# A change to a kernel

A Trainium2 kernel in Tile for eight cores. Each change is traced through the code before it is run; then its result is given, and at the end why.

## The inputs

From the reference program:

~~~python
D_MODEL = 1024
BATCH = 1
SEQ = 1024
DEPTH = 1
D_MIX = D_MODEL
GDN_HEADS = 4
GDN_HEAD_DIM = 128
GDN_WIDTH = GDN_HEADS * GDN_HEAD_DIM
POOL_WINDOWS = (2, 4, 8, 16)
POOL_GROUPS = len(POOL_WINDOWS)
POOL_WIDTH = D_MIX - GDN_WIDTH
POOL_GROUP_DIM = POOL_WIDTH // POOL_GROUPS
CONV_K = 4
CHUNK = 64
D_FF = ((8 * D_MODEL // 3 + 255) // 256) * 256
D_IN = 4 * GDN_WIDTH + 2 * GDN_HEADS + POOL_WIDTH
N_MOD = 9
EPS = 1e-6
kernel_name = "hybrid_gdn_pool_macaron_adaln"
_drawn_inputs = setup_float32
def setup_float32(seed: int = 0) -> dict:
    key = jax.random.key(0)
    ks = jax.random.split(key, 24)
    f32 = jnp.float32
    L, D = DEPTH, D_MODEL
    def nrm(k, shape, scale):
        return jax.random.normal(k, shape, f32) * scale
    def gain(k, shape):
        return 1.0 + 0.02 * jax.random.normal(k, shape, f32)
    dt = jnp.exp(jax.random.uniform(ks[11], (L, GDN_HEADS), f32, np.log(1e-3), np.log(1e-1)))
    return {
        "x": nrm(ks[0], (BATCH, SEQ, D), 1.0),
        "c": nrm(ks[1], (BATCH, D), 1.0),
        "w_ada": nrm(ks[2], (L, D, N_MOD * D), 0.5 * D ** -0.5),
        "b_ada": nrm(ks[3], (L, N_MOD * D), 0.01),
        "norm_ffn1": gain(ks[4], (L, D)),
        "ffn1_gate": nrm(ks[5], (L, D, D_FF), D ** -0.5),
        "ffn1_up": nrm(ks[6], (L, D, D_FF), D ** -0.5),
        "ffn1_down": nrm(ks[7], (L, D_FF, D), D_FF ** -0.5),
        "norm_mix": gain(ks[8], (L, D)),
        "w_in": nrm(ks[9], (L, D, D_IN), D ** -0.5),
        "conv_w": nrm(ks[10], (L, CONV_K, 3 * GDN_WIDTH), CONV_K ** -0.5),
        "a_log": jnp.log(jax.random.uniform(ks[12], (L, GDN_HEADS), f32, 1.0, 16.0)),
        "dt_bias": dt + jnp.log(-jnp.expm1(-dt)),
        "gdn_norm": gain(ks[13], (L, GDN_HEAD_DIM)),
        "pool_w": nrm(ks[14], (L, POOL_GROUPS, POOL_GROUP_DIM, POOL_GROUP_DIM), POOL_GROUP_DIM ** -0.5),
        "pool_scale": gain(ks[15], (L, POOL_WIDTH)),
        "w_out": nrm(ks[16], (L, D_MIX, D), D_MIX ** -0.5),
        "norm_ffn2": gain(ks[17], (L, D)),
        "ffn2_gate": nrm(ks[18], (L, D, D_FF), D ** -0.5),
        "ffn2_up": nrm(ks[19], (L, D, D_FF), D ** -0.5),
        "ffn2_down": nrm(ks[20], (L, D_FF, D), D_FF ** -0.5),
        "final_norm": gain(ks[21], (D,)),
    }
def setup_float32(seed=0):
    import zlib
    import numpy as np
    out = dict(_drawn_inputs(seed))
    spreads = {}
    factors = {'b_ada': 5.518,
     'norm_ffn1': 8.0,
     'norm_mix': 8.0,
     'a_log': 2.745,
     'gdn_norm': 38.744,
     'pool_scale': 28.714,
     'norm_ffn2': 40.699,
     'final_norm': 7.84}
    for name, (base, spread) in spreads.items():
        noise = np.random.default_rng([zlib.crc32(name.encode()), seed]).standard_normal(out[name].shape)
        drawn = base * np.exp(spread * noise) if base else spread * noise
        out[name] = __import__('jax').numpy.asarray(drawn.astype(out[name].dtype))
    for name, factor in factors.items():
        out[name] = (out[name] * factor).astype(out[name].dtype)
    return out
def setup_inputs():
    return {k: jnp.asarray(v).astype(jnp.bfloat16) for k, v in setup_float32(0).items()}
~~~

## The kernel

This version passes the check below. Parts that the changes do not touch are left out, as marked.

~~~python
import itertools
import math
import concourse.bass as bass
from concourse import mybir
from concourse.libnrt import PhysicalAddress, get_dma_mask_from_physical, logical_to_physical_core_id
BF = mybir.dt.bfloat16
F32 = mybir.dt.float32
I32 = mybir.dt.int32
AF = mybir.ActivationFunctionType
ALU = mybir.AluOpType
AX = mybir.AxisListType
GROUPS = [list(range(8))]
ALL = ("core_a", "core_b", "hbm")
EPS = 1e-6
HL = 16
TE = 128 + HL
OW = 1026
SENDS = ((0, 640), (640, 896), (896, OW))
COLS = [0, 320, 640, 896, 1024]
DIAGS = [t * 12 + b + h for b in (4, 8, 0) for h in range(4) for t in range(4)]
PRE = 132
KSTEPS = [[(3 * r + c, r) for r in range(7)] + ([(21, 7)] if c == 2 else []) for c in range(3)]
def input_shard_spec():
    return {"w_ada": (None, ALL, None), "c": (None, ALL)}
def kernel(tc, ins, outs):
    nc = tc.nc
    pid = nc.partition_id()
# ... lines 28 to 38 left out
def _body(tc, nc, pid, ins, outs, cp, bp, aw, ap, wp, op, pp, pq):
    def bank(name, dtype=F32):
        return pp.tile([128, 512 if dtype == F32 else 1024], dtype, tag="bank", name=name)
    def bank2(name, dtype=F32):
        return pq.tile([128, 512 if dtype == F32 else 1024], dtype, tag="bank2", name=name)
    def H(t, h):
        return t[:, h * 128:(h + 1) * 128]
    def pv(t, n):
        return t.rearrange("p (h t) -> p h t", h=n)
    def W(name, shape, dtype, offset):
        return aw.tile(shape, dtype, name=name, offset=offset)
    def P(name, shape, dtype, offset):
        return ap.tile(shape, dtype, name=name, offset=offset)
    def exchange(out, in_, **kw):
        with tc.collective(replica_groups=GROUPS, shared_outs=[out], sems=1) as cc:
            (recv,) = cc.sems
            inc = cc.remote_dma_broadcast_einops(out, in_, remote_sem=recv, **kw)
            cc.wait_inc(recv, inc, acquire=[out])
    def dep(later, earlier, sync=True):
        tc.add_manual_dep(later.ins, earlier.ins.name, mybir.DependencyInfo(
            mybir.DependencyClass.Sync if sync else mybir.DependencyClass.NoSync, mybir.DependencyReason.DATA), reason="order")
    tab = {"load": None, "users": []}
    def table(name):
        ld = nc.scalar.preload_act_table_set(name)
        for ins_ in tab["users"]:
            dep(ld, ins_, False)
        tab["load"], tab["users"] = ld, []
    def act_t(*a, **kw):
        ins_ = nc.scalar.activation(*a, **kw)
        dep(ins_, tab["load"], False)
        tab["users"].append(ins_)
        return ins_
    loads = []
    def load(out, in_, lag=3):
        ins_ = nc.sync.dma_start(out=out, in_=in_)
        if lag and len(loads) >= lag:
            dep(ins_, loads[-lag])
        loads.append(ins_)
        return ins_
    table("natural_log_exp_and_others")
    c_sb = cp.tile([128, 1], BF, name="c_sb")
    nc.sync.dma_start(out=c_sb[:], in_=ins["c"][:].rearrange("o p -> p o"))
    xt = bp.tile([128, 8 * OW], BF, name="xt", tag="xt")[:, 0:8192].rearrange("p (i d) -> p i d", d=1024)
# ... lines 82 to 87 left out
    rowa = cp.tile([128, 128], BF, name="rowa")
    nc.sync.dma_start(out=rowa[0:72, :], in_=ins["b_ada"][0].rearrange("(a p) -> a p", p=128))
    nc.sync.dma_start(out=rowa[72:80, :], in_=ins["norm_ffn1"][0].rearrange("(a p) -> a p", p=128))
    rowb = cp.tile([32, 128], BF, name="rowb")
# ... lines 92 to 96 left out
    crow = cp.tile([48, 128], BF, name="crow")
# ... lines 98 to 102 left out
    g1 = bp.tile([128, 8, 384], BF, name="g1", tag="gw")
    u1 = bp.tile([128, 8, 384], BF, name="u1", tag="uw")
# ... lines 105 to 113 left out
    alog = cp.tile([128, 4], BF, name="alog")
    nc.sync.dma_start(out=alog[:], in_=ins["a_log"][0].partition_broadcast(128))
    dtb = cp.tile([128, 4], BF, name="dtb")
# ... lines 117 to 119 left out
    wd1 = bp.tile([128, 22, 1024], BF, name="wd1", tag="wd")
# ... lines 121 to 123 left out
    pw = bp.tile([128, 4, 128], BF, name="pw")
    load(pw[:], ins["pool_w"][0].rearrange("g i o -> i g o"))
    fnb = bp.tile([128, 1024], BF, name="fnb")
    load(fnb[:], ins["final_norm"][:].partition_broadcast(128))
    wsrc = cp.tile([128, 256], BF, name="wsrc")
    nc.gpsimd.memset(wsrc[:], 0.0)
    identf = cp.tile([128, 128], F32, name="identf")
# ... lines 131 to 133 left out
    ident = cp.tile([128, 128], BF, name="ident")
# ... lines 135 to 137 left out
    epst = cp.tile([128, 1], F32, name="epst")
    nc.vector.memset(epst[:], EPS)
    qbias = cp.tile([128, 1], F32, name="qbias")
    nc.vector.memset(qbias[:], -0.5 * math.log(128.0))
    onec = cp.tile([128, 1], F32, name="onec")
    nc.vector.memset(onec[:], 1.0)
    ones = cp.tile([128, 128], BF, name="ones")
    nc.vector.memset(ones[:], 1.0)
    ce = cp.tile([128, 1], F32, name="ce")
    nc.vector.tensor_scalar(ce[:], c_sb[:], -1.0, 80.0, op0=ALU.mult, op1=ALU.min)
    act_t(ce[:], ce[:], AF.Exp)
    nc.vector.tensor_scalar(ce[:], ce[:], 1.0, None, op0=ALU.add)
    nc.vector.reciprocal(ce[:], ce[:])
    cs = cp.tile([128, 1], BF, name="cs")
    nc.vector.tensor_tensor(cs[:], ce[:], c_sb[:], op=ALU.mult)
    modc = cp.tile([128, 72], F32, name="modc")
    vec = cp.tile([128, 101], F32, name="vec")
    def modpart(lo, hi, nm, wada, base):
        n = hi - lo
        ps = bank("ps_mod" + nm)
        for j in range(n):
            nc.tensor.matmul(ps[:, j:j + 1], lhsT=wada[:, (lo + j - base) * 128:(lo + j - base + 1) * 128], rhs=cs[:],
                             start=True, stop=True)
        part = cp.tile([128, n], F32, name="mpart" + nm)
        cpy = nc.vector.tensor_copy(part[:], ps[:, 0:n])
        every = cp.tile([128, 8, n], F32, name="mevery" + nm)
        exchange(every[:], part[:], repeat="R p f -> S p R f")
        return every, cpy
    def modsum(lo, hi, every):
        i1 = nc.vector.tensor_reduce(modc[:, lo:hi], every[:].rearrange("p r f -> p f r"), axis=AX.X, op=ALU.add)
        nc.vector.tensor_tensor(modc[:, lo:hi], modc[:, lo:hi], vec[:, lo:hi], op=ALU.add)
        return i1
    sc = cp.tile([128, 3, 8], F32, name="sc")
    def scales(i, m, v):
        nc.vector.tensor_scalar(sc[:, i], modc[:, m * 8:m * 8 + 8], 1.0, None, op0=ALU.add)
        return nc.vector.tensor_tensor(sc[:, i], sc[:, i], vec[:, v:v + 8], op=ALU.mult)
    def warm(n, after=None, bk=None):
        ps = (bk or bank)("warm")
        mm = after
        for _ in range(n):
            m1 = nc.tensor.matmul(ps[:, 0:256], lhsT=ones[:], rhs=wsrc[:], start=True, stop=True)
            if mm is not None:
                dep(m1, mm, False)
            mm = m1
        return mm
    warm(22)
    everya, cpya = modpart(0, 16, "a", wadaA, 0)
    warm(6)
    for ld in early:
        dep(ld, cpya)
    pst = bank("ps_rows", BF)
    nc.tensor.transpose(pst[:, 0:80], rowa[0:80, :], ident[0:80, 0:80])
    nc.vector.tensor_copy(vec[:, 0:80], pst[:, 0:80])
    warm(8)
    ss = cp.tile([128, 8], F32, name="ss")
    sh3 = cp.tile([128, 2, 2], F32, name="sh3")
    rs = cp.tile([128, 8], F32, name="rs")
    hT = P("hT", [128, 8, 1024], BF, 0)
    last = {}
    pgs1 = [None] * 3
    def norm_half(hf):
        for i in range(hf * 4, hf * 4 + 4):
# ... lines 200 to 205 left out
            elif i % 2 == 0:
                i1 = nc.scalar.activation(junk[:], xt[:, i], AF.Square, accum_out=ss[:, i:i + 1])
                if hf == 1:
                    dep(i1, last["a"], False)
            else:
                i1 = nc.vector.scalar_tensor_tensor(junk[:], xt[:, i], 1.0, xt[:, i], op0=ALU.mult, op1=ALU.mult,
                                                    accum_out=ss[:, i:i + 1])
                if hf == 1:
                    dep(i1, last["v"], False)
            grp = {0: {1: (0, 2), 3: (2, 4)}, 1: {7: (4, 8)}}[hf].get(i)
            if grp:
                gs = slice(*grp)
                act_t(rs[:, gs], ss[:, gs], AF.Ln, scale=1.0 / 1024, bias=epst[:])
                last["rs"] = act_t(rs[:, gs], rs[:, gs], AF.Exp, scale=-0.5)
                if grp == (2, 4):
                    modsum(0, 16, everya)
                    mods_ = scales(0, 1, 72)
                for n in range(*grp):
                    i1 = nc.vector.tensor_scalar(xt[:, n], xt[:, n], rs[:, n:n + 1], None, op0=ALU.mult)
                    if grp == (2, 4):
                        dep(i1, mods_, False)
        yield
        for k in range(8):
            if hf == 1 and k == 4:
                yield
            ps = (bank2, bank)[hf]("ps_tr", BF)
            for i in range(4):
                mm = nc.tensor.transpose(ps[:, i * 128:(i + 1) * 128], xt[:, hf * 4 + i, k * 128:(k + 1) * 128], ident[:])
                if hf == 0 and last.get("g"):
                    dep(mm, last["g"], False)
            dst = hT[:, k, hf * 512:(hf + 1) * 512]
            if k in (1, 4, 7):
                last["a"] = nc.scalar.activation(dst, ps[:, 0:512], AF.Identity, scale=sc[:, 0, k:k + 1], bias=modc[:, k:k + 1])
            else:
                last["v"] = nc.vector.tensor_scalar(dst, ps[:, 0:512], sc[:, 0, k:k + 1], modc[:, k:k + 1],
                                                    op0=ALU.mult, op1=ALU.add)
            if hf == 0:
                for kk in ([k - 2] if k >= 2 else []) + ([6, 7] if k == 7 else []):
                    for c in range(3):
                        if kk == 0:
                            pgs1[c] = bank("ps_g%d" % c)
                        m1 = nc.tensor.matmul(pgs1[c][:], lhsT=g1[:, kk, c * 128:(c + 1) * 128], rhs=hT[:, kk, 0:512],
                                              start=kk == 0, stop=kk == 7)
                        dep(m1, last["g"] if kk and last.get("g") else mm, False)
                        if c == 0:
                            dep(m1, mm, False)
                        last["g"] = m1
    for _ in norm_half(0):
        pass
    lastv = last["v"]
    def gate_up(gt, ut, rhs, width, nm, place, recvs, pgs):
        hl = width - 128
        acts = [place("act%s%d" % (nm, c), [128, 8, width], BF, 16384 + c * 16 * width) for c in range(3)]
        def gate(c, hf):
            pgs[c] = bank("ps_g%d" % c)
            for k in range(8):
                nc.tensor.matmul(pgs[c][:], lhsT=gt[:, k, c * 128:(c + 1) * 128], rhs=rhs(k, hf),
                                 start=k == 0, stop=k == 7)
        def up(c, hf):
# ... lines 265 to 269 left out
            sg = wp.tile([128, 512], BF, name="sg")
# ... lines 271 to 285 left out
        with tc.collective(replica_groups=GROUPS, shared_outs=[r_[:] for r_ in recvs], sems=3) as cc:
            sems = cc.sems
            incs = []
            for c in range(3):
# ... lines 290 to 293 left out
                if c == 1:
                    cc.wait_inc(sems[0], incs[0], acquire=[recvs[0][:]])
            cc.wait_inc(sems[1], incs[1], acquire=[recvs[1][:]])
            cc.wait_inc(sems[2], incs[2], acquire=[recvs[2][:]])
    rc1 = []
    ffn1 = gate_up(g1, u1, lambda k, hf: hT[:, k, hf * 512:(hf + 1) * 512], TE, "1", P, rc1, pgs1)
# ... lines 300 to 302 left out
    nega = cp.tile([128, 4], F32, name="nega")
# ... lines 304 to 316 left out
    cw = cp.tile([128, 48], F32, name="cw")
# ... lines 318 to 322 left out
    tri = cp.tile([128, 128], BF, name="tri")
# ... lines 324 to 328 left out
    masknb = cp.tile([128, 128], BF, name="masknb")
    nc.gpsimd.tensor_copy(masknb[:], maskn[:])
    maskt = cp.tile([128, 128], F32, name="maskt")
# ... lines 332 to 343 left out
    lmask = cp.tile([128, 7, 128], BF, name="lmask")
# ... lines 345 to 347 left out
    flagt = cp.tile([128, 8], F32, name="flagt")
    nc.vector.memset(flagt[:, 0:1], 0.0)
    nc.vector.memset(flagt[:, 1:8], 1.0)
    flag = cp.tile([128, 1], F32, name="flag")
# ... lines 352 to 354 left out
    invc = cp.tile([128, 4, 128], F32, name="invc")
    flagn = cp.tile([128, 1], F32, name="flagn")
# ... lines 357 to 367 left out
    def load_win(*cols):
        for lo_, hi_ in cols:
            for k in (0, 4):
                load(win[:, k:k + 4, lo_:hi_], winv[:, k:k + 4, lo_:hi_])
    load_win((2048, 2304), (512, 768), (768, 1024), (1024, 1280), (1280, 1536))
    next(ffn1)
    xoT = op.tile([128, 8, TE], BF, name="xoT")
    hm = cp.tile([128, 2, 8], F32, name="hm")
# ... lines 376 to 379 left out
    dw = bp.tile([128, 8 * OW], BF, name="dw", tag="xt")
# ... lines 381 to 391 left out
        ps = bank2("ps_xo", BF)
# ... lines 393 to 395 left out
    ps = bank2("ps_xh", BF)
# ... lines 397 to 401 left out
    JB = [(0, 3), (3, 6), (6, 8)]
# ... lines 403 to 410 left out
    x1T = op.tile([128, 8, TE], F32, name="x1T")
# ... lines 412 to 420 left out
    everyc = cp.tile([128, 8, 32], F32, name="everyc")
    def late_mod(after):
        n = 32
        ps = bank2("ps_modc")
        for j in range(n):
            src = wadaB1[:, j * 128:(j + 1) * 128] if j < 16 else wadaB2[:, (j - 16) * 128:(j - 15) * 128]
            mm = nc.tensor.matmul(ps[:, j:j + 1], lhsT=src, rhs=cs[:], start=True, stop=True)
            dep(mm, after, False)
            after = mm
        partc = cp.tile([128, n], F32, name="partc")
        nc.vector.tensor_copy(partc[:], ps[:, 0:n])
        exchange(everyc[:], partc[:], repeat="R p f -> S p R f")
        return after
    def norm_T(xT, w, si, shift, out, nm):
        ps = bank("ps_n" + nm)
        for j0, j1 in (JB if nm == "2" else [(0, 4), (4, 6), (6, 8)]):
            sq = wp.tile([128, 512], BF, name="sqn")
            nc.scalar.activation(sq[:, 0:(j1 - j0) * w], xT[:, j0:j1].rearrange("p j t -> p (j t)"), AF.Square)
            for j in range(j0, j1):
                mm = nc.tensor.matmul(ps[:, 0:w], lhsT=ones[:], rhs=sq[:, (j - j0) * w:(j - j0 + 1) * w], start=j == 0, stop=j == 7)
            if nm == "2" and j0 == 3:
                late_mod(mm)
        last["nm"] = mm
        warm(12 if nm == "2" else 8, mm)
        rstd = op.tile([128, TE], F32, name="rstd")
        act_t(rstd[:, 0:w], ps[:, 0:w], AF.Ln, scale=1.0 / 1024, bias=epst[:])
        act_t(rstd[:, 0:w], rstd[:, 0:w], AF.Exp, scale=-0.5)
        for q in range(4):
            tmp = P("tmpn%d" % q, [128, 2, TE], F32, (20576 if nm == "2" else 32768) + 1152 * q)
            nc.vector.tensor_tensor(tmp[:, :, 0:w], xT[:, 2 * q:2 * q + 2], rstd[:, 0:w].unsqueeze(1).to_broadcast([128, 2, w]),
                                    op=ALU.mult)
            for j in range(2 * q, 2 * q + 2):
                b_ = modc[:, shift * 8 + j:shift * 8 + j + 1]
                a_ = sc[:, si, j:j + 1]
                t_ = tmp[:, j % 2, 0:w]
                if j % 2 == 0:
                    last["na"] = nc.scalar.activation(out[:, j], t_, AF.Identity, bias=b_, scale=a_)
                    tab["users"].append(last["na"])
                elif j == 7:
                    last["nv"] = nc.vector.tensor_scalar(out[:, j], t_, a_, b_, op0=ALU.mult, op1=ALU.add)
                else:
                    nc.gpsimd.tensor_scalar(out[:, j], t_, a_, b_, op0=ALU.mult, op1=ALU.add)
    h2T = op.tile([128, 8, TE], BF, name="h2T")
    norm_T(x1T, TE, 1, 3, h2T, "2")
# ... lines 465 to 468 left out
    g2 = bp.tile([128, 8, 256], BF, name="g2", tag="gw")
    u2 = bp.tile([128, 8, 256], BF, name="u2", tag="uw")
    for m in range(8):
        load(wo[:, m], wov[:, m])
    for t_, v_ in ((g2, gv2), (u2, uv2)):
        for k in range(0, 8, 4):
            load(t_[:, k:k + 4], v_[:, k:k + 4, bass.ds(pid * 256, 256)])
    wdx = bp.tile([128, 22528], BF, name="wdx", tag="wd")
# ... lines 477 to 479 left out
    for t_, v_ in ((gl, gv2), (ul, uv2)):
# ... lines 481 to 489 left out
    ps = bank2("ps_ba")
    for k in range(8):
        nc.tensor.matmul(ps[:, 0:8], lhsT=h2T[:, k, HL:TE], rhs=win[:, k, 2048:2056], start=k == 0, stop=k == 7)
    y = cp.tile([128, 8], F32, name="y")
    nc.vector.tensor_scalar(y[:, 0:4], ps[:, 0:4], -1.0, None, op0=ALU.mult)
    nc.vector.tensor_tensor(y[:, 4:8], ps[:, 4:8], dtb[:], op=ALU.add)
    ya = cp.tile([128, 8], F32, name="ya")
# ... lines 497 to 499 left out
    sp = cp.tile([128, 8], F32, name="sp")
    nc.vector.scalar_tensor_tensor(sp[:], y[:], 0.0, ya[:], op0=ALU.max, op1=ALU.add)
    gg = cp.tile([128, 4], F32, name="gg")
    nc.vector.tensor_tensor(gg[:], sp[:, 4:8], nega[:], op=ALU.mult)
    gh = cp.tile([128, 2, 4], BF, name="gh")
    nc.vector.tensor_copy(gh[:, 0], gg[:])
    nc.vector.tensor_tensor(gh[:, 1], gg[:], gh[:, 0], op=ALU.subtract)
    ghn = cp.tile([128, 2, 4], BF, name="ghn")
    nc.vector.tensor_scalar(ghn[:], gh[:], -1.0, None, op0=ALU.mult)
    table("exp_and_others")
    beta = cp.tile([128, 4], F32, name="beta")
    act_t(beta[:], sp[:, 0:4], AF.Exp, scale=-1.0)
    pre = P("pre", [128, 12, PRE], BF, 16384)
    def run(gen):
        for _ in gen:
            pass
    def project(ch, bk, ev=None):
        ps = bk("ps_pj%d" % ch)
# ... lines 518 to 523 left out
        src = ps[:, 0:2 * PRE].rearrange("p (m t) -> p m t", t=PRE)
        i1 = nc.vector.tensor_scalar(pre[:, ch:ch + 2, 0:4], src[:, :, 0:4], flag[:], None, op0=ALU.mult)
# ... lines 526 to 530 left out
    def conv(ch, bk, dst, n):
        ps = bk("ps_cv%d" % ch)
# ... lines 533 to 538 left out
        th = wp.tile([128, 512], F32, name="ri")
# ... lines 540 to 551 left out
    ps = bank2("ps_gc")
# ... lines 553 to 556 left out
    tt = cp.tile([128, 12], F32, name="tt")
    nc.vector.tensor_copy(tt[:, 0:8], ps[:, 0:8])
    nc.vector.tensor_tensor(tt[:, 8:12], tt[:, 4:8], tt[:, 0:4], op=ALU.subtract)
    et = cp.tile([128, 12], F32, name="et")
    bege = cp.tile([128, 4], F32, name="bege")
    decn = P("decn", [128, 512], BF, 21600)
    M = P("M", [128, 512], BF, 37376)
    Lm = P("Lm", [128, 6, 512], BF, 30208)
    L6 = P("L6", [128, 512], BF, 36352)
    def LV(b):
        return L6 if b == 6 else Lm[:, b]
    kd = P("kd", [128, 4, 128], BF, 38400)
    ruw = P("ruw", [128, 4, 256], BF, 39424)
    brk2 = cp.tile([128, 4], F32, name="brk2")
    rk2 = cp.tile([128, 4], F32, name="rk2")
    ssk = cp.tile([128, 4], F32, name="ssk")
# ... lines 573 to 575 left out
    for p in range(2):
# ... lines 577 to 585 left out
        sq = wp.tile([128, 256], BF, name="sqk")
# ... lines 587 to 599 left out
    etb = cp.tile([128, 4], BF, name="etb")
    def level(b, p, eng):
        return eng.tensor_tensor(pv(LV(b)[:, p * 256:(p + 1) * 256], 2), pv(M[:, p * 256:(p + 1) * 256], 2),
                                 lmask[:, b].unsqueeze(1).to_broadcast([128, 2, 128]), op=ALU.mult)
    vchain = [None]
    def vq(ins_):
        if vchain[0] is not None:
            dep(ins_, vchain[0], False)
        vchain[0] = ins_
        return ins_
    def invert_ssk(p):
        h2 = slice(2 * p, 2 * p + 2)
        dep(vq(nc.vector.tensor_scalar(ssk[:, h2], psG[p][:, 256:258], 4.0 * EPS, None, op0=ALU.add)), actd[p])
        vq(nc.vector.reciprocal(rk2[:, h2], ssk[:, h2]))
        vq(nc.vector.tensor_tensor(brk2[:, h2], rk2[:, h2], beta[:, h2], op=ALU.mult))
    def matrix(p):
        for m in range(2):
            h = 2 * p + m
            vq(nc.vector.scalar_tensor_tensor(H(M, h), H(psG[p], m), brk2[:, h:h + 1], H(decn, h), op0=ALU.mult, op1=ALU.mult))
    psl = [None, None]
    def first(p):
        vq(level(0, p, nc.vector))
        psl[p] = bank("ps_L0", BF)
        for m in range(2):
            nc.tensor.transpose(H(psl[p], m), H(Lm[:, 0], 2 * p + m), ident[:])
    def start_dt(p):
        DT[p] = wp.tile([128, 256], BF, name="DT%d" % p)
        return vq(nc.vector.tensor_tensor(pv(DT[p][:], 2), idb, pv(psl[p][:, 0:256], 2), op=ALU.subtract))
    def start_dn(p):
        Dn[p] = wp.tile([128, 256], BF, name="Dn%d" % p)
        return vq(nc.vector.tensor_tensor(pv(Dn[p][:], 2), idb, pv(Lm[:, 0, p * 256:(p + 1) * 256], 2), op=ALU.subtract))
# ... lines 631 to 651 left out
    later = []
    def flush(n, after):
        for o_, i_, s_ in later[:n]:
            dep(nc.vector.tensor_scalar(o_, i_, s_, None, op0=ALU.mult), after, False)
        del later[:n]
# ... lines 657 to 659 left out
        ps = bank2("ps_kn", BF)
# ... lines 661 to 669 left out
    rka = cp.tile([128, 4], F32, name="rka")
    def g_values():
        rkb = cp.tile([128, 4], F32, name="rkb")
# ... lines 673 to 678 left out
        ps = bank2("ps_vn", BF)
# ... lines 680 to 688 left out
    def g_last():
        ps = bank2("ps_L6", BF)
        for h in range(4):
            mm = nc.tensor.transpose(H(ps, h), H(L6, h), ident[:])
            if h < 3:
                yield mm
        nc.vector.tensor_scalar(L6T[0:64, :].rearrange("p (h t) -> p h t", t=128)[:, :, 64:128],
                                ps[0:64, 0:512].rearrange("p (h t) -> p h t", t=128)[:, :, 64:128], -1.0, None, op0=ALU.mult)
        yield mm
# ... lines 698 to 702 left out
    def g_pool(q):
        ps = bank2("ps_p")
# ... lines 705 to 714 left out
        yield mm
    def pool_sums(q, after, sync=False):
        g0 = 2 * q
        i1 = nc.gpsimd.tensor_scalar(pT[:, g0:g0 + 2, 0:HL], pT[:, g0:g0 + 2, 0:HL], flag[:], 0.0, op0=ALU.mult, op1=ALU.add)
        dep(i1, after, sync)
        cur = pT
        lo = 0
# ... lines 722 to 738 left out
    def g_decay():
        ps = bank2("ps_dT", BF)
        for h in range(4):
            mm = nc.tensor.transpose(H(ps, h), H(decn, h), ident[:])
            if h < 3:
                yield mm
        nc.vector.tensor_tensor(pv(dect[:], 4), pv(ps[:, 0:512], 4), ident[:].unsqueeze(1).to_broadcast([128, 4, 128]), op=ALU.add)
        yield mm
    cdi = P("cdi", [128, 4, 128], BF, 23648)
    for h in range(4):
        i1 = nc.gpsimd.tensor_scalar(cdi[:, h], ident[:], et[:, 4 + h:5 + h], 0.0, op0=ALU.mult, op1=ALU.add)
        dep(i1, lastl, False)
    def side():
        yield from g_keys()
        for p in range(2):
            yield from conv(8 + 2 * p, bank2, vS[:, p * 256:(p + 1) * 256], 2)
        yield from g_pool(0)
        yield from g_last()
        yield from g_values()
        yield from g_pool(1)
        yield from project(0, bank2)
        yield from project(2, bank2)
    fill = side()
    chain = [None]
    def seq(mm):
        if chain[0] is not None:
            dep(mm, chain[0], False)
        chain[0] = mm
    def pump(n):
        for _ in range(n):
            mm = next(fill, None)
            if mm is not None:
                seq(mm)
    u = op.tile([128, 4, 128], BF, name="u")
    wn = op.tile([128, 4, 128], BF, name="wn")
    send1 = op.tile([128, 8, 192], BF, name="send1")
    s1v = send1[:].rearrange("p (h t) c -> p h t c", t=2)
    YG = op.tile([128, 2, 512], BF, name="YG")
    V = P("V", [128, 4, 128], BF, 33280)
    evac = (nc.scalar.copy, nc.vector.tensor_copy)
    def y_step(b):
# ... lines 780 to 786 left out
        for p in range(2):
            Y = wp.tile([128, 256], BF, name="Y%d" % p)
# ... lines 789 to 791 left out
    def half(t, b, odd):
        return t.rearrange("p (n two s) -> p n two s", two=2, s=1 << b)[:, :, odd, :]
    def packed(t, b):
        return t.rearrange("p (n s) -> p n s", s=1 << b)
    def dt_step(pd, p, m, Y, b, start, stop):
        o_ = packed(pd[:, m * 64:(m + 1) * 64], b)
        if p == 1:
            seq(nc.tensor.matmul(o_, lhsT=ident[:], rhs=half(H(DT[p], m), b, 1), start=start, stop=False))
        seq(nc.tensor.matmul(o_, lhsT=H(Dn[p], m), rhs=half(H(Y, m), b, 1), start=start and p == 0, stop=stop))
    def dt_new(pd, p, b):
        new = half(DT[p][:], b, 1)
        if p == 0:
            return nc.vector.tensor_tensor(new, packed(pd[:, 0:128], b), new, op=ALU.add)
        return nc.scalar.copy(new, packed(pd[:, 0:128], b))
# ... lines 806 to 831 left out
        ps = bank("ps_YG")
# ... lines 833 to 839 left out
        ps = bank("ps_V")
# ... lines 841 to 849 left out
    cc = cm.__enter__()
# ... lines 851 to 879 left out
    for mm in g_decay():
        seq(mm)
    mix = op.tile([128, 8, 128], BF, name="mix")
    gcol = cp.tile([128, 1], F32, name="gcol")
    nc.vector.tensor_scalar(gcol[:], vec[:, 100:101], 0.5, None, op0=ALU.mult)
    wps = []
    WB = [(0, 4), (4, 6), (6, 8)]
    def w_part(ms, b, after=None):
        for m in ms:
            for d in range(*WB[b]):
                mm = nc.tensor.matmul(H(wps[b], d - WB[b][0]), lhsT=wo[:, m, d * 128:(d + 1) * 128], rhs=mix[:, m],
                                      start=(d == WB[b][0] and m == 4), stop=(d == WB[b][1] - 1 and m == 3))
                if after is not None:
                    dep(mm, after, False)
                    after = mm
        return mm
# ... lines 896 to 899 left out
    def z_part(m, after, k0, n=4):
        for k in range(k0, k0 + n):
            mm = nc.tensor.matmul(H(pz, m), lhsT=win[:, k, 1536 + m * 128:1536 + (m + 1) * 128],
                                  rhs=h2T[:, k, HL:TE], start=(m == 0 and k == 0), stop=(m == 3 and k == 7))
            dep(mm, after, False)
            after = mm
        if m == 3 and k0 == 4:
            th = wp.tile([128, 512], F32, name="ri")
            act_t(th[:], pz[:], AF.Tanh, scale=0.5)
            nc.vector.scalar_tensor_tensor(zg[:], th[:], 1.0, pz[:], op0=ALU.add, op1=ALU.mult)
        return after
    def q_part(after, n):
        for h in range(4):
            if n == 0:
                mm = nc.tensor.matmul(H(psq, h), lhsT=ident[:], rhs=H(qdT, h), start=h == 0, stop=False)
            else:
                mm = nc.tensor.matmul(H(psq, h), lhsT=wn[:, h], rhs=H(inT, h), start=False, stop=h == 3)
            dep(mm, after, False)
            after = mm
        if n == 1:
            nc.vector.tensor_copy(qp[:], psq[:])
        return after
    def pool_part(after):
        ps = bank("ps_pw")
        for g in range(4):
            mm = nc.tensor.matmul(H(ps, g), lhsT=pw[:, g], rhs=pld[:, g], start=g == 0, stop=g == 3)
            dep(mm, after, False)
            after = mm
        for g in range(4):
            nc.vector.tensor_scalar(mix[:, 4 + g], H(ps, g), vec[:, 96 + g:97 + g], None, op0=ALU.mult)
        return after
    S = P("S", [128, 8, 64], BF, 30208)
# ... lines 932 to 934 left out
    c456 = P("c456", [128, 192], BF, 32128)
    cc.wait_inc(sem1, inc1, acquire=[recv1[:]])
    def RT(c):
        return recv1[:, c, 0:128]
    def RB(c):
        return recv1[:, c, 128:192]
    def apply(out, lt, rhs, add, start=True, stop=True):
        seq(nc.tensor.matmul(out, lhsT=ident[:], rhs=add, start=start, stop=False))
        seq(nc.tensor.matmul(out, lhsT=lt, rhs=rhs, start=False, stop=stop))
    def zf(m, k0):
        chain[0] = z_part(m, chain[0], k0)
    qconv = itertools.chain(*[conv(2 * p, bank2, qS[:, p * 256:(p + 1) * 256], 2) for p in range(2)])
    def qf(n):
        for _ in range(n):
            mm = next(qconv, None)
            if mm is not None:
                seq(mm)
# ... lines 952 to 958 left out
    ps = bank("ps_S")
# ... lines 960 to 962 left out
    ps = bank("ps_S")
    apply(ps[:, 0:64], RT(2), S[:, 2], RB(2))
    nc.vector.tensor_copy(S[:, 3], ps[:, 0:64])
    ps = bank("ps_C")
# ... lines 967 to 972 left out
    ps = bank("ps_S")
    apply(ps[:, 0:64], RT(3), S[:, 3], RB(3))
    dep(q0, nc.vector.tensor_copy(S[:, 4], ps[:, 0:64]), False)
    ps = bank("ps_C")
# ... lines 977 to 980 left out
    ps = bank("ps_S")
# ... lines 982 to 1016 left out
    chain[0] = pool_part(chain[0])
    cc.wait_inc(sem2, inc2, acquire=[recv2[:]])
    cm.__exit__(None, None, None)
    epsq = cp.tile([128, 1], F32, name="epsq")
    nc.vector.memset(epsq[:], 512.0 * EPS * EPS)
    og = wp.tile([128, 512], F32, name="ri")
# ... lines 1023 to 1027 left out
    for p in range(2):
# ... lines 1029 to 1036 left out
        sq[p] = wp.tile([128, 256], BF, name="sqk")
# ... lines 1038 to 1040 left out
    for p in range(2):
        pp_ = slice(p * 256, (p + 1) * 256)
        ps = bank("ps_on")
        seq(nc.tensor.matmul(ps[:, 0:256], lhsT=ones[:], rhs=sqq[:, pp_], start=True, stop=False))
        seq(nc.tensor.matmul(ps[:, 0:256], lhsT=ones[:], rhs=sq[p][:], start=False, stop=True))
        ro = P("ro%d" % p, [128, 256], F32, 39424 + 1024 * p)
        act_t(ro[:], ps[:, 0:256], AF.Ln, scale=1.0 / 128, bias=epsq[:])
        act_t(ro[:], ro[:], AF.Exp, scale=-0.5)
        nc.vector.scalar_tensor_tensor(og[:, pp_], pso[p][:, 0:256], gcol[:], zg[:, pp_], op0=ALU.mult, op1=ALU.mult)
        lastmix = nc.vector.tensor_tensor(mix[:, 2 * p:2 * p + 2].rearrange("p h t -> p (h t)"), og[:, pp_], ro[:], op=ALU.mult)
    dep(modsum(40, 72, everyc), lastmix, False)
    scales(2, 7, 88)
    oall = bp.tile([128, 8 * OW], BF, name="oall", tag="xt")[:].rearrange("p (r d) -> p r d", d=OW)
    hall = [W("hall%d" % q, [128, 8, 512], BF, 8192 * q) for q in range(2)]
    cm = tc.collective(replica_groups=GROUPS, shared_outs=[hall[0][:], hall[1][:]], sems=2)
    cc = cm.__enter__()
    mm = chain[0]
    for b in (1, 2):
        mm = w_part((4, 5, 6, 7), b, mm)
    for b in range(3):
        mm = w_part((0, 1), b, mm)
    x2T = P("x2T", [128, 8, 128], F32, 16384)
    for b in (0, 2, 1):
        mm = w_part((2, 3), b, mm)
        for d in range(*WB[b]):
            po = H(wps[b], d - WB[b][0])
            if b == 2:
                t_ = P("x2s%d" % d, [128, 128], F32, 23552 + 512 * d)
                nc.scalar.activation(t_[:], po, AF.Identity, scale=modc[:, 40 + d:41 + d])
                nc.gpsimd.tensor_tensor(x2T[:, d], t_[:], x1T[:, d, HL:TE], op=ALU.add)
            else:
                nc.vector.scalar_tensor_tensor(x2T[:, d], po, modc[:, 40 + d:41 + d], x1T[:, d, HL:TE],
                                               op0=ALU.mult, op1=ALU.add)
    warm(5, mm)
    h3 = P("h3", [128, 8, 128], BF, 20480)
    norm_T(x2T, 128, 2, 6, h3, "3")
    x2n = P("x2n", [128, 1024], F32, 22528)
    for q in range(2):
        ps = bank("ps_x2")
        for k in range(4):
            mm = nc.tensor.transpose(H(ps, k), x2T[:, 4 * q + k], identf[:])
            dep(mm, last["nm"], False)
        dep(nc.scalar.copy(x2n[:, q * 512:(q + 1) * 512], ps[:]), last["na"], False)
    hinc = [cc.remote_dma_broadcast_einops(hall[q][:], h3[:, 4 * q:4 * q + 4].rearrange("p k t -> p (k t)"),
                                           remote_sem=cc.sems[q], repeat="R p f -> S p R f") for q in range(2)]
    for q in range(2):
        cc.wait_inc(cc.sems[q], hinc[q], acquire=[hall[q][:]])
    cm.__exit__(None, None, None)
    table("silu_and_others")
    actl = P("actl", [128, 6, 128], BF, 40960)
    lps = {}
    nmm = 0
    for nm, wt, bk in (("g", gl, bank), ("u", ul, bank2)):
        for b, n in ((0, 4), (1, 2)):
            ps = lps[nm, b] = bk("ps_l" + nm)
            for m in range(n):
                for k in range(8):
# ... lines 1098 to 1103 left out
    for b, n in ((0, 4), (1, 2)):
        sg = wp.tile([128, 512], BF, name="sg")
        act_t(sg[:, 0:n * 128], lps["g", b][:, 0:n * 128], AF.Silu)
        nc.vector.tensor_tensor(actl[:, 4 * b:4 * b + n].rearrange("p m t -> p (m t)"), sg[:, 0:n * 128],
                                lps["u", b][:, 0:n * 128], op=ALU.mult)
    nc.vector.tensor_scalar(hm[:, 1], modc[:, 64:72], 0.5, None, op0=ALU.mult)
    m8d = P("m8d", [128, 8, 128], BF, 26624)
    for k in range(8):
        dep(nc.vector.tensor_scalar(m8d[:, k], ident[:], hm[:, 1, k:k + 1], None, op0=ALU.mult), last["nv"], False)
    m8b = P("m8b", [128, 1024], F32, 28672)
    for q in range(2):
        ps = bank("ps_m8")
        nc.tensor.matmul(ps[:], lhsT=ones[:], rhs=m8d[:, 4 * q:4 * q + 4].rearrange("p k t -> p (k t)"),
                         start=True, stop=True)
        nc.vector.tensor_copy(m8b[:, q * 512:(q + 1) * 512], ps[:])
    wdb = W("wdb", [128, 12, 1024], BF, 16384)
    for n, g in enumerate([8, 10, 12, 14, 1, 3, 5, 7, 9, 11, 13, 15]):
        wrow[g] = wdb[:, n]
# ... lines 1122 to 1124 left out
    hv = [h_[:].rearrange("p r (k t) -> p r k t", t=128) for h_ in hall]
    dep(nc.gpsimd.memset(oall.rearrange("p r d -> p (r d)").bitcast(F32), 0.0), gatemm)
    act2 = [P("act2%d" % c, [128, 8, 128], BF, 32768 + 2048 * c) for c in range(2)]
    rc2 = [P("rc2%d" % c, [128, 8, 128], BF, 36864 + 2048 * c) for c in range(2)]
    cm = tc.collective(replica_groups=GROUPS, shared_outs=[rc2[0][:], rc2[1][:], oall], sems=3)
    cc = cm.__enter__()
    sems = cc.sems
    incs = []
    for c in range(2):
        for hf in range(2):
# ... lines 1135 to 1139 left out
            sg = wp.tile([128, 512], BF, name="sg")
            act_t(sg[:], pg[:], AF.Silu)
            nc.vector.tensor_tensor(act2[c][:, 4 * hf:4 * hf + 4].rearrange("p s t -> p (s t)"), sg[:], pu[:], op=ALU.mult)
        incs.append(cc.remote_dma_broadcast_einops(rc2[c][:], act2[c][:], remote_sem=sems[c], rearrange="R p S f -> S p R f"))
    for c in range(2):
        cc.wait_inc(sems[c], incs[c], acquire=[rc2[c][:]])
    table("natural_log_exp_and_others")
    def route(arm, src, dst):
        base = arm.logical - arm.logical % 8
        a, b = (logical_to_physical_core_id(base + r, arm.node_id_4) for r in (src, dst))
        return PhysicalAddress.from_phys(b, node_id=arm.node_id_4), get_dma_mask_from_physical(a, b)
    def to_rank0(dst, src, sem):
        for arm in tc.SwitchCoreId([mybir.EngineType.Pool]):
            me = arm.logical % 8
            if me:
                to, mask = route(arm, me, 0)
                cc.remote_dma(dst(me), src, remote_sem=sem, pid=to.pnc, routing_id=to.rid, dma_engine_mask=mask)
    yps = [bank("ps_y%d" % q) for q in range(4)]
    s2 = cp.tile([128, 4], F32, name="s2")
    x3 = P("x3", [128, 1024], F32, 8192)
    x3g = P("x3g", [128, OW], BF, 12288)
    st0 = [(actl[:, i_], 16 + i_) for i_ in range(6)] + [(rc2[0][:, r], 2 * r) for r in range(8)]
    st1 = [(rc2[1][:, r], 2 * r + 1) for r in range(8)]
    prev = None
    for q, a in ((0, 0), (1, 0), (0, 1), (1, 1), (2, 0), (2, 1), (3, 0), (3, 1)):
# ... lines 1165 to 1173 left out
        if a == 0:
            continue
        nc.vector.tensor_tensor(x3[:, qs], yq, m8b[:, qs], op=ALU.mult)
        nc.vector.tensor_tensor(x3[:, qs], x3[:, qs], x2n[:, qs], op=ALU.add)
        junk = bank2("junk2")
        nc.scalar.activation(junk[:, 0:wq], x3[:, qs], AF.Square, accum_out=s2[:, q:q + 1])
        nc.vector.tensor_tensor(x3g[:, qs], x3[:, qs], fnb[:, qs], op=ALU.mult)
    rf = x3g[:, 1024:OW].bitcast(F32)
    nc.vector.tensor_reduce(rf, s2[:], axis=AX.X, op=ALU.add)
    act_t(rf, rf, AF.Ln, scale=1.0 / 1024, bias=epst[:])
    act_t(rf, rf, AF.Exp, scale=-0.5)
    for lo, hi in SENDS:
        to_rank0(lambda me: oall[:, me, lo:hi].bitcast(F32), x3g[:, lo:hi].bitcast(F32), sems[2])
    for arm in tc.SwitchCoreId([mybir.EngineType.Pool]):
        if arm.logical % 8 == 0:
            total = len(SENDS) * sum(bin(route(arm, r, 0)[1]).count("1") for r in range(1, 8))
            cc.wait_inc(sems[2], total, acquire=[oall])
    cm.__exit__(None, None, None)
    ov = outs[0][0].rearrange("(r p) d -> p r d", p=128)
    fo = P("fo", [128, 8, 1024], BF, 16384)
    nc.vector.tensor_scalar(fo[:, 0], x3g[:, 0:1024], rf, None, op0=ALU.mult)
    nc.sync.dma_start(out=ov[:, 0], in_=fo[:, 0])
    for r in range(1, 8):
        nc.vector.tensor_scalar(fo[:, r], oall[:, r, 0:1024], oall[:, r, 1024:OW].bitcast(F32), None, op0=ALU.mult)
        nc.sync.dma_start(out=ov[:, r], in_=fo[:, r])
~~~

## The check

Each version is built for the chip and then run in the instruction-level simulator with its race detector on. The run must end, and the outputs must be finite and agree with the reference within bounds. A version can fail by a data race, a semaphore race, a deadlock, NaN or inf, wrong values, a read of memory that it has not written, or a refusal by the build. The simulator fills memory that was never written with NaN and refuses most reads of bytes that still belong to an earlier tile. Tile gives a tile its slot at its first write; tiles of one tag take their slots in the order in which the code first writes them, while other ready work may be reordered; a deadlock over slots is found when the kernel is built. The race detector takes semaphore waits and drains, with what follows from them, as order. Queue order serves between TensorE's matmuls and transposes, except in the row-tile case below; on another engine it does not order a compute instruction's write after an earlier compute instruction's read, whatever the distance. It also counts as data races, when nothing orders them, two engines on one PSUM bank and 32-partition quadrant, reads included; two matmuls from different row tiles of one tiling mode into one bank and quadrant; and two Pool instructions in which different Q7 cores both read or both write the same 16 partitions, the cores being counted from each operand's start partition. A wait on an engine's compute instruction covers its earlier compute instructions. Most reads of SBUF or PSUM bytes last written under another tensor's name are refused, padding included.

## Change 1, to the kernel above

~~~diff
--- before.py
+++ after.py
@@ -168,9 +168,9 @@
         nc.vector.tensor_tensor(modc[:, lo:hi], modc[:, lo:hi], vec[:, lo:hi], op=ALU.add)
         return i1
     sc = cp.tile([128, 3, 8], F32, name="sc")
-    def scales(i, m, v):
-        nc.vector.tensor_scalar(sc[:, i], modc[:, m * 8:m * 8 + 8], 1.0, None, op0=ALU.add)
-        return nc.vector.tensor_tensor(sc[:, i], sc[:, i], vec[:, v:v + 8], op=ALU.mult)
+    def scales(i, m, v, eng=nc.vector):
+        eng.tensor_scalar(sc[:, i], modc[:, m * 8:m * 8 + 8], 1.0, 0.0, op0=ALU.add, op1=ALU.add)
+        return eng.tensor_tensor(sc[:, i], sc[:, i], vec[:, v:v + 8], op=ALU.mult)
     def warm(n, after=None, bk=None):
         ps = (bk or bank)("warm")
         mm = after
@@ -188,7 +188,7 @@
     pst = bank("ps_rows", BF)
     nc.tensor.transpose(pst[:, 0:80], rowa[0:80, :], ident[0:80, 0:80])
     nc.vector.tensor_copy(vec[:, 0:80], pst[:, 0:80])
-    warm(8)
+    warm(18)
     ss = cp.tile([128, 8], F32, name="ss")
     sh3 = cp.tile([128, 2, 2], F32, name="sh3")
     rs = cp.tile([128, 8], F32, name="rs")
@@ -219,11 +219,9 @@
                 last["rs"] = act_t(rs[:, gs], rs[:, gs], AF.Exp, scale=-0.5)
                 if grp == (2, 4):
                     modsum(0, 16, everya)
-                    mods_ = scales(0, 1, 72)
+                    scales(0, 1, 72, nc.gpsimd)
                 for n in range(*grp):
                     i1 = nc.vector.tensor_scalar(xt[:, n], xt[:, n], rs[:, n:n + 1], None, op0=ALU.mult)
-                    if grp == (2, 4):
-                        dep(i1, mods_, False)
         yield
         for k in range(8):
             if hf == 1 and k == 4:
@@ -240,6 +238,8 @@
                 last["v"] = nc.vector.tensor_scalar(dst, ps[:, 0:512], sc[:, 0, k:k + 1], modc[:, k:k + 1],
                                                     op0=ALU.mult, op1=ALU.add)
             if hf == 0:
+                if k == 2:
+                    mm = warm(3, mm)
                 for kk in ([k - 2] if k >= 2 else []) + ([6, 7] if k == 7 else []):
                     for c in range(3):
                         if kk == 0:
@@ -441,7 +441,7 @@
             if nm == "2" and j0 == 3:
                 late_mod(mm)
         last["nm"] = mm
-        warm(12 if nm == "2" else 8, mm)
+        warm(12, mm) if nm == "2" else warm(4, m8_part(mm))
         rstd = op.tile([128, TE], F32, name="rstd")
         act_t(rstd[:, 0:w], ps[:, 0:w], AF.Ln, scale=1.0 / 1024, bias=epst[:])
         act_t(rstd[:, 0:w], rstd[:, 0:w], AF.Exp, scale=-0.5)
@@ -1050,6 +1050,22 @@
         lastmix = nc.vector.tensor_tensor(mix[:, 2 * p:2 * p + 2].rearrange("p h t -> p (h t)"), og[:, pp_], ro[:], op=ALU.mult)
     dep(modsum(40, 72, everyc), lastmix, False)
     scales(2, 7, 88)
+    nc.vector.tensor_scalar(hm[:, 1], modc[:, 64:72], 0.5, None, op0=ALU.mult)
+    m8d = P("m8d", [128, 8, 128], BF, 26624)
+    for k in range(8):
+        nc.gpsimd.tensor_scalar(m8d[:, k], ident[:], hm[:, 1, k:k + 1], 0.0, op0=ALU.mult, op1=ALU.add)
+    m8b = P("m8b", [128, 1024], F32, 28672)
+    def m8_part(after):
+        banks = []
+        for q in range(2):
+            ps = bank("ps_m8")
+            mm = nc.tensor.matmul(ps[:], lhsT=ones[:], rhs=m8d[:, 4 * q:4 * q + 4].rearrange("p k t -> p (k t)"),
+                                  start=True, stop=True)
+            dep(mm, after, False)
+            after = mm
+            banks.append(ps)
+        last["m8"] = banks
+        return after
     oall = bp.tile([128, 8 * OW], BF, name="oall", tag="xt")[:].rearrange("p (r d) -> p r d", d=OW)
     hall = [W("hall%d" % q, [128, 8, 512], BF, 8192 * q) for q in range(2)]
     cm = tc.collective(replica_groups=GROUPS, shared_outs=[hall[0][:], hall[1][:]], sems=2)
@@ -1065,7 +1081,7 @@
         for d in range(*WB[b]):
             po = H(wps[b], d - WB[b][0])
             if b == 2:
-                t_ = P("x2s%d" % d, [128, 128], F32, 23552 + 512 * d)
+                t_ = P("x2s%d" % d, [128, 128], F32, 20480 + 512 * d)
                 nc.scalar.activation(t_[:], po, AF.Identity, scale=modc[:, 40 + d:41 + d])
                 nc.gpsimd.tensor_tensor(x2T[:, d], t_[:], x1T[:, d, HL:TE], op=ALU.add)
             else:
@@ -1074,6 +1090,8 @@
     warm(5, mm)
     h3 = P("h3", [128, 8, 128], BF, 20480)
     norm_T(x2T, 128, 2, 6, h3, "3")
+    for q in range(2):
+        dep(nc.vector.tensor_copy(m8b[:, q * 512:(q + 1) * 512], last["m8"][q][:]), last["nv"], False)
     x2n = P("x2n", [128, 1024], F32, 22528)
     for q in range(2):
         ps = bank("ps_x2")
@@ -1106,16 +1124,6 @@
         act_t(sg[:, 0:n * 128], lps["g", b][:, 0:n * 128], AF.Silu)
         nc.vector.tensor_tensor(actl[:, 4 * b:4 * b + n].rearrange("p m t -> p (m t)"), sg[:, 0:n * 128],
                                 lps["u", b][:, 0:n * 128], op=ALU.mult)
-    nc.vector.tensor_scalar(hm[:, 1], modc[:, 64:72], 0.5, None, op0=ALU.mult)
-    m8d = P("m8d", [128, 8, 128], BF, 26624)
-    for k in range(8):
-        dep(nc.vector.tensor_scalar(m8d[:, k], ident[:], hm[:, 1, k:k + 1], None, op0=ALU.mult), last["nv"], False)
-    m8b = P("m8b", [128, 1024], F32, 28672)
-    for q in range(2):
-        ps = bank("ps_m8")
-        nc.tensor.matmul(ps[:], lhsT=ones[:], rhs=m8d[:, 4 * q:4 * q + 4].rearrange("p k t -> p (k t)"),
-                         start=True, stop=True)
-        nc.vector.tensor_copy(m8b[:, q * 512:(q + 1) * 512], ps[:])
     wdb = W("wdb", [128, 12, 1024], BF, 16384)
     for n, g in enumerate([8, 10, 12, 14, 1, 3, 5, 7, 9, 11, 13, 15]):
         wrow[g] = wdb[:, n]
@@ -1148,14 +1156,9 @@
         base = arm.logical - arm.logical % 8
         a, b = (logical_to_physical_core_id(base + r, arm.node_id_4) for r in (src, dst))
         return PhysicalAddress.from_phys(b, node_id=arm.node_id_4), get_dma_mask_from_physical(a, b)
-    def to_rank0(dst, src, sem):
-        for arm in tc.SwitchCoreId([mybir.EngineType.Pool]):
-            me = arm.logical % 8
-            if me:
-                to, mask = route(arm, me, 0)
-                cc.remote_dma(dst(me), src, remote_sem=sem, pid=to.pnc, routing_id=to.rid, dma_engine_mask=mask)
     yps = [bank("ps_y%d" % q) for q in range(4)]
-    s2 = cp.tile([128, 4], F32, name="s2")
+    s2 = cp.tile([128, 5], F32, name="s2")
+    part = s2[:, 4:5]
     x3 = P("x3", [128, 1024], F32, 8192)
     x3g = P("x3g", [128, OW], BF, 12288)
     st0 = [(actl[:, i_], 16 + i_) for i_ in range(6)] + [(rc2[0][:, r], 2 * r) for r in range(8)]
@@ -1178,14 +1181,20 @@
         junk = bank2("junk2")
         nc.scalar.activation(junk[:, 0:wq], x3[:, qs], AF.Square, accum_out=s2[:, q:q + 1])
         nc.vector.tensor_tensor(x3g[:, qs], x3[:, qs], fnb[:, qs], op=ALU.mult)
+        if q == 2:
+            nc.vector.tensor_reduce(part, s2[:, 0:3], axis=AX.X, op=ALU.add)
+            nc.vector.tensor_scalar(part, part, 1.0 / 1024, EPS, op0=ALU.mult, op1=ALU.add)
     rf = x3g[:, 1024:OW].bitcast(F32)
-    nc.vector.tensor_reduce(rf, s2[:], axis=AX.X, op=ALU.add)
-    act_t(rf, rf, AF.Ln, scale=1.0 / 1024, bias=epst[:])
+    act_t(rf, s2[:, 3:4], AF.Ln, scale=1.0 / 1024, bias=part)
     act_t(rf, rf, AF.Exp, scale=-0.5)
-    for lo, hi in SENDS:
-        to_rank0(lambda me: oall[:, me, lo:hi].bitcast(F32), x3g[:, lo:hi].bitcast(F32), sems[2])
     for arm in tc.SwitchCoreId([mybir.EngineType.Pool]):
-        if arm.logical % 8 == 0:
+        me = arm.logical % 8
+        if me:
+            to, mask = route(arm, me, 0)
+            for lo, hi in SENDS:
+                cc.remote_dma(oall[:, me, lo:hi].bitcast(F32), x3g[:, lo:hi].bitcast(F32), remote_sem=sems[2],
+                              pid=to.pnc, routing_id=to.rid, dma_engine_mask=mask)
+        else:
             total = len(SENDS) * sum(bin(route(arm, r, 0)[1]).count("1") for r in range(1, 8))
             cc.wait_inc(sems[2], total, acquire=[oall])
     cm.__exit__(None, None, None)
@@ -1194,5 +1203,6 @@
     nc.vector.tensor_scalar(fo[:, 0], x3g[:, 0:1024], rf, None, op0=ALU.mult)
     nc.sync.dma_start(out=ov[:, 0], in_=fo[:, 0])
     for r in range(1, 8):
-        nc.vector.tensor_scalar(fo[:, r], oall[:, r, 0:1024], oall[:, r, 1024:OW].bitcast(F32), None, op0=ALU.mult)
-        nc.sync.dma_start(out=ov[:, r], in_=fo[:, r])
+        for lo, hi in ((0, 512), (512, 1024)) if r == 1 else ((0, 1024),):
+            nc.vector.tensor_scalar(fo[:, r, lo:hi], oall[:, r, lo:hi], oall[:, r, 1024:OW].bitcast(F32), None, op0=ALU.mult)
+            nc.sync.dma_start(out=ov[:, r, lo:hi], in_=fo[:, r, lo:hi])
~~~

### Trace

1. Hunks in order.
- `scales` gains `eng` and an `op1` add of 0.0. It touches `sc` and `modc`.
- `warm(8)` becomes `warm(18)`: one slot of tag "bank".
- The first `scales` moves to Pool and the `mods_` edge goes.
- At `k == 2`, `warm(3, mm)` takes another "bank" tile.
- `norm_T` "3" calls `m8_part`, which takes two more "bank" tiles.
- `hm[:, 1]`, `m8d` and `m8b` are hoisted, with `m8d` on Pool.
- `x2s` moves from base 23552 to 20480.
- The `m8b` copies now follow `norm_T` "3", and the old block goes.
- `to_rank0` goes and `s2` grows to 5 columns, column 4 being `part`.
- A partial sum is formed at `q == 2`, and Ln takes `bias=part`.
- Three switches over the sends and one for the wait become one switch.
- The row 1 output is written in halves.

2. `scales(0, 1, 72, nc.gpsimd)`. The operands are `modc[:, 8:16]`, `vec[:, 72:80]` and `sc[:, 0]`, all SBUF F32 of shape [128, 8]. The Trainium skill's PSUM page bars Pool from PSUM, and none of these is in PSUM. `vec[:, 72:80]` was written by the copy from `pst[:, 0:80]`, and `modc` by `modsum(0, 16, everya)` on the line above.
Can the second Pool instruction read stale `sc`? Both instructions start at partition 0 with the same partitions, so one Q7 core serves each 16-partition group in both. The read-after-write is a tile dependency that Tile tracks. The readers, `scale=sc[:, 0, k:k + 1]` on ACT and the DVE `tensor_scalar`, come later in the code and so get a wait. The value is (m + 1 + 0) * v, as before.

3. Does removing `mods_` leave a dangling name? Both printed uses are removed. Lines 200 to 205 of `norm_half` are left out, so a use there cannot be seen. The lost edge was NoSync, which asks for an order and not for a wait.

4. `warm(3, mm)` at hf 0, k 2. At k 0 and 1 the transposes go to `bank2` and no gate tile exists. At k 2, `mm` is the fourth transpose, and three matmuls into a "bank" tile follow it. Then kk = 0 allocates `ps_g0` to `ps_g2`, and their first matmuls are ordered after the last warm matmul. At k 7, kk takes 5, 6 and 7 without another warm tile.
Can the extra tile wedge the tag? Its accessors are only those three matmuls. They need `ones`, `wsrc` and the transposes, and none needs a later "bank" tile. It releases itself. It is a bank of its own touched by TensorE alone, so no two engines meet there. `warm(18)` only adds matmuls to the same kind of tile.

5. `m8_part` as a name. `warm(12, mm) if nm == "2" else warm(4, m8_part(mm))` evaluates `m8_part` only for "3". That call stands after `def m8_part`, and the closure resolves at call time. `hm` is a cp tile [128, 2, 8] created earlier.

6. Bytes of the P pool.
- `x2T` 16384..20480
- `h3` 20480..22528
- `x2n` 22528..26624
- `m8d` 26624..28672
- `m8b` 28672..32768
- `tmpn` "3" from 32768: 4 × 1152, to 37376

`WB[2]` is (6, 8), so `x2s6` was at 23552 + 3072 = 26624, inside `m8d`. With `m8d` now written earlier and read later, the old place would have collided. The new place is 20480 + 3072 = 23552..24064, and `x2s7` is 24064..24576. Both lie above `h3`, clear of `m8d`, and inside `x2n`.
Does `x2n` take those bytes too early? It is written from transposes of all of `x2T`. Slices 6 and 7 of `x2T` come from the Pool add that reads `x2s`, and `dep(mm, last["nm"], False)` puts the transposes behind the last norm matmul, which needs those slices, so the last reader has finished before the copy can run.

7. Earlier tenants of `m8d` and `m8b`. Printed ones are `Lm` (30208..36352), `S` (30208..31232) and `c456` (32128..32512). Their uses belong to the chain before `cc.wait_inc(sem2, ...)` and the output norm, ahead of the hoisted block. Others may be in left-out lines. The printed code after the hoist reads, among others, `mix`, `wo`, `x1T`, `x2T`, `modc`, `fnb`, the weights and the hall tiles, none of them placed in these ranges. The next tenant is `fo` at 16384..32768. Its first write follows the final sums that read `m8b` and `x2n`, with Tile's release between.

8. `m8d` on Pool: `ident` BF, pointer scalar `hm[:, 1, k]` F32, then add 0.0. `cdi` has the same form, with all operands in SBUF from partition 0. For k 0, 4 and 7 the writes cover columns 0..128, 512..640 and 896..1024. The matmuls at q 0 and 1 read `m8d[:, 0:4]` and `m8d[:, 4:8]`, fully written. The output is 512 F32, exactly one bank, with `start=True`.
`hm[:, 1]` needs `modc[:, 64:72]`, written by `modsum(40, 72, everyc)` two lines earlier.

9. Slots around "3". The "bank" order is `warm(5)`, `ps_n3`, two `ps_m8`, `warm(4)`, two `ps_x2`. The `ps_m8` tiles are released by the copies behind `last["nv"]`. Is that a cycle?
- `nv` is the j 7 `tensor_scalar`, which needs `rstd`, and so `ps_n3`, all written before `ps_m8`.
- `warm(4)` and `ps_x2` may wait for slots, but neither feeds `nv`.
- The `wps` tiles are freed by the `x2T` evacuation.

At most four tiles (`ps_n3`, two `ps_m8`, `warm`) are needed before release starts. `yps` later needs four at once, so four slots exist. No cycle forms. The DVE copies touch only the `ps_m8` banks, after their matmuls.

10. Final norm. The pairs with a = 1 come as q 0, 1, 2, 3. At q 2, `s2[:, 0:3]` has received its three `accum_out` writes, the third just above the reduce. `part` is then sum/1024 + EPS. At q 3 ACT writes column 3, disjoint from column 4. Ln computes s3/1024 + `part`, the same mean plus EPS as before. `bias=part` is a [128, 1] SBUF F32 operand, legal for ACT by the Trainium skill's ScalarE page. `rf` is first written by Ln and only then read by Exp, so nothing unwritten is read. Column 4 is written by the reduce before its in-place scale.

11. The merged switch. Ranks 1 to 7 issue columns 0..640, 640..896 and 896..1026. The last contains `rf` at 1024..1026. Each reads `x3g` and writes `oall[:, me]`. Even F32 boundaries hold: 2052 bytes a row, and 640, 896 and 1026 are even.
The wait total is 3 × the sum of mask bits over the seven senders, which matches three sends each. Rank 0 sends nothing and waits only on peers. No peer waits for rank 0 inside the switch. The semaphore is still `sems[2]`, and the full count covers every increment. Holding the first send until all of `x3g` is ready costs only time.

12. Output halves. At r 1: 0..512 and 512..1024. At r 2 to 7: 0..1024. Every column of `fo[:, r]` and `ov[:, r]` is written once, and each DMA reads what the DVE wrote just before. The scalar `oall[:, r, 1024:OW]` arrived with the third send or, on other ranks, is zero from the memset.

13. Weighing. No step produced a fault. The riskiest new access is the early Pool write of `m8d` at 26624. The line `t_ = P("x2s%d" % d, [128, 128], F32, 20480 + 512 * d)` closes it by moving the one later tenant away. What remains open is unseen lines of `norm_half` and unseen P tiles. The forecast is that the version passes.

Verdict before the run: it passes the check (chance of passing: 84 in 100).

### Result

The version passed the check.

## Why change 1 passed

A near version deadlocked:

~~~text
concourse.bass_interp.DeadlockException: Deadlock detected!
Tile x2s6_1999 (needed by I-2000, InstActivation from kernel.py::1085) is waiting for a slot of tag 'offset=26624 bytes=512 bufs=1 align_bytes=32' of pool 'arena_p' (bufs=1); live tiles on the bytes of that tag's free slots: m8d_1935.
If tiles on the same bytes must be live at the same time, give one of them other bytes, for example with offset= or a larger ring window.
Core 0, ins I-2001, InstTensorTensor from kernel.py::1086 deadlocked waiting for instruction I-2000, InstActivation from kernel.py::1085 to complete in instruction I-2001
[cut]
~~~

From that version to this one:

~~~diff
--- before.py
+++ after.py
@@ -1082,5 +1082,5 @@
             po = H(wps[b], d - WB[b][0])
             if b == 2:
-                t_ = P("x2s%d" % d, [128, 128], F32, 23552 + 512 * d)
+                t_ = P("x2s%d" % d, [128, 128], F32, 20480 + 512 * d)
                 nc.scalar.activation(t_[:], po, AF.Identity, scale=modc[:, 40 + d:41 + d])
                 nc.gpsimd.tensor_tensor(x2T[:, d], t_[:], x1T[:, d, HL:TE], op=ALU.add)
~~~

The riskiest spot is the hoisted `m8d`, at 26624..28672 of the P arena. It is now written before the `x2T` evacuation and read only by the `ps_m8` matmuls inside `norm_T` "3". The `x2s` tiles exist for `d` 6 and 7.

From base 23552 they fell on 26624..27136 and 27136..27648, both inside the live `m8d`. From base 20480 they fall on 23552..24064 and 24064..24576. That range is above `h3` and inside the bytes of `x2n`, which is written only from transposes of the finished `x2T`.

The near version differs only in that base. Its message says `x2s6_1999` waits for the slot at offset 26624 while `m8d_1935` is live. The circle follows from the code: `m8d` is freed by the `m8_part` matmuls, which `dep(mm, after, False)` puts behind the `ps_n3` matmuls. Those need all of `x2T`, whose slice 6 comes from the Pool add that needs `x2s6`. The message names that add as the waiting I-2001.

The deciding rule is in the message: tiles that must be live together on the same bytes need different bytes. Tile finds this at build, so the near version gives no program for a chip.

The trace in hindsight. Step 6 decided it: it added up the P arena and found that the old base put `x2s6` in `m8d`, the very tile pair in the near version's message.

One phrase in step 13 is false: "moving the one later tenant away". From the old base two tenants lay in `m8d`: `x2s6` at 26624 and `x2s7` at 27136.

Step 3 left open a use of `mods_` in the unprinted lines of `norm_half`, and step 7 left open other arena tenants in unprinted lines; the pass settles both for the checker. Step 9 inferred the slots of tag "bank" from `yps`, since the pool's size is not printed; the pass shows no slot deadlock. Its premise, "`yps` later needs four at once", does not hold: a tile takes its slot at its first write, and the printed pair order finishes and reads q 0 and 1 before it comes to q 2, so two slots would serve `yps`. Also in step 9, "all written before `ps_m8`" holds for `ps_n3` alone: `norm_T` writes `rstd` and the j 7 `tensor_scalar` after its call of `m8_part`, and neither needs a later "bank" tile.

To carry over. When a change writes a tile at a fixed arena offset earlier while its last reader stays late, list every tile first written in between, expand loop-dependent offsets for each index, and check for shared bytes. If the late reader depends on such a tile, Tile deadlocks at build.
